# A change to a kernel

A Trainium2 kernel in raw Bass. Each change is traced through the code before it is run; then its result is given, and at the end why.

## The inputs

From the reference program:

~~~python
D_MODEL = 1024
BATCH = 1
SEQ = 256
DEPTH = 2
M_HEADS = 4
M_HEAD_DIM = 128
M_WIDTH = M_HEADS * M_HEAD_DIM
M_CONV = 4
M_CHUNK = 128
M_INIT = -1e30
ROPE_DIM = 64
ROPE_THETA = 10000.0
S_HEADS = 8
S_HEAD_DIM = ROPE_DIM
S_WIDTH = S_HEADS * S_HEAD_DIM
S_KV_RANK = 256
IDX_HEADS = 4
IDX_DIM = ROPE_DIM
IDX_TOPK_MAX = 256
S_QBLOCK = 64
DA_HEADS = 4
DA_HEAD_DIM = ROPE_DIM
DA_V_DIM = 2 * DA_HEAD_DIM
DA_WIDTH = DA_HEADS * DA_V_DIM
DA_QBLOCK = 128
N_BRANCH = 3
BRANCH_WIDTH = 512
FF_DIM = ((8 * D_MODEL + 3 * 256 - 1) // (3 * 256)) * 256
EPS = 1e-6
_SEG_SIZES = (
    2 * M_WIDTH,
    M_WIDTH,
    M_WIDTH,
    2 * M_HEADS,
    S_WIDTH,
    S_KV_RANK,
    IDX_HEADS * IDX_DIM,
    IDX_DIM,
    IDX_HEADS,
    2 * DA_HEADS * DA_HEAD_DIM,
    2 * DA_HEADS * DA_HEAD_DIM,
    DA_WIDTH,
    N_BRANCH * D_MODEL,
)
IN_COLS = sum(_SEG_SIZES)
RET_HEADS = 4
RET_QK_DIM = D_MODEL // RET_HEADS
RET_V_DIM = 2 * RET_QK_DIM
RET_V_TOTAL = RET_HEADS * RET_V_DIM
def setup_inputs(seed=0):
    out = dict(first_inputs(seed))
    for name, value in second_inputs(seed + 1).items():
        if name != "x":
            out[name + "_2"] = value
    return out
def setup_inputs(seed=0):
    import zlib
    import numpy as np
    out = dict(_drawn_inputs(seed))
    spreads = {}
    factors = {'b_gate': 2.691,
     'dsa_kv_norm_g': 3.349,
     'dsa_q_norm_g': 3.19,
     'dsa_k_norm_g': 8.0,
     'norm_ffn0_2': 3.4,
     'norm_final_2': 22.844,
     'norm_mix0_2': 4.488,
     'norm_mix1_2': 8.0,
     'norm_ffn1_2': 64.0}
    for name, (base, spread) in spreads.items():
        noise = np.random.default_rng([zlib.crc32(name.encode()), seed]).standard_normal(out[name].shape)
        drawn = base * np.exp(spread * noise) if base else spread * noise
        out[name] = __import__('jax').numpy.asarray(drawn.astype(out[name].dtype))
    for name, factor in factors.items():
        out[name] = (out[name] * factor).astype(out[name].dtype)
    return out
~~~

## The kernel

This version passes the check below. Parts that the changes do not touch are left out, as marked.

~~~python
import math
from contextlib import ExitStack
import numpy as np
import concourse.bass as bass
from concourse import mybir
F32 = mybir.dt.float32
F32R = mybir.dt.float32r
I32 = mybir.dt.int32
ALU = mybir.AluOpType
ACT = mybir.ActivationFunctionType
AX = mybir.AxisListType
P = 128
D = 1024
KT = D // P
SEQ = 256
TT = SEQ // P
DEPTH = 2
HALF = 512
# ... lines 19 to 31 left out
RH = 4
D_FF = 3584
NE = 8
# ... lines 35 to 40 stand in the diff
EXPERT_SPLIT = NE * (4 * GROUPS + 2 * len(DOWN_SPLIT))
ZF = TT * (IN_COLS - C_O)
# ... lines 43 to 55 left out
G_MIX0, G_FFN0, G_MIX1, G_FFN1, G_CW2 = 126, 134, 142, 150, 158
G_ROWS = 182
class Signal:
    def __init__(self, name, sem):
        self.name, self.sem = name, sem
        self.marked, self.seen = 0, {}
    def tick(self, n=1):
        self.marked += n
        return n
class Engine:
    def __init__(self, eng, name, points):
        self.eng, self.name = eng, name
        self.points, self.at_point = points, {}
    def next(self, sig, n=1):
        sig.seen[self.name] = sig.seen.get(self.name, 0) + n
        return sig.seen[self.name]
    def latest(self, sig):
        return sig.marked
    def point(self, name, sig):
        i = self.at_point[name, sig.name] = self.at_point.get((name, sig.name), -1) + 1
        return self.points[name][i][sig.name]
def build(nc, a, out):
    ctx = ExitStack()
    with ctx:
        def sb(name, shape, dt=F32):
            return ctx.enter_context(nc.sbuf_tensor(name, shape, dt))
        def signal(name):
            return Signal(name, ctx.enter_context(nc.semaphore(name)))
        const = sb("const", [P, K_COLS])
        gcol = sb("gcol", [P, G_ROWS])
        qk_gain = sb("qk_gain", [P, 4, DEPTH, HD])
        gateb = sb("gateb", [M_HEADS, DEPTH * 2])
        bgate = sb("bgate", [DEPTH * 6, HALF])
# ... lines 89 to 101 stand in the diff
        fin_g = ybuf[:, K2_COLS:K2_COLS + D]
        tmp = sb("tmp", [P, 4, HALF])
        msel = sb("msel", [P, 384])
        rowf = ybuf[0:M_HEADS, 4 * SEQ:12 * SEQ].rearrange("p (r t) -> p r t", t=SEQ)
        xsum = sb("xsum", [P, 4, TT])
        hsum = sb("hsum", [P, 4, 80])
# ... lines 108 to 116 left out
        cz = sb("causal2", [P, SEQ])
        top8 = sb("top8", [P, 8])
        rt = sb("rt", [P, 12, TT, NE])
        cmp = sb("cmp", [P, 2, NE * NE])
# ... lines 121 to 126 stand in the diff
            z = mx("z", [P, ZF])
            v_ext = mx("v_ext", [P, TT, M_HEADS, M_DH + 1])
            CP = KT * (SEQ + 3)
            qkbuf = mx("qkbuf", [P, CP + KT * SEQ])
# ... lines 131 to 133 left out
            pbuf = mx("pbuf", [P, 6, HALF])
# ... lines 135 to 138 left out
        with ExitStack() as ffns:
            def fx(name, shape, dt=F32R):
# ... lines 141 to 160 stand in the diff
        putT = ckvT
        ysb = xnT[:, :, :].rearrange("p (s k) t -> p s (k t)", s=2)
        R_LOGIT, R_RANK, R_M0, R_M1, R_TMP, R_MASK, R_GATE, R_SLOT = range(8)
        hb = tmp[:, 0:2, :]
        sg = tmp[:, 2:4, :]
        loaded = [signal(f"weights_loaded{i}") for i in range(RING)]
        params = signal("params_loaded")
        stored = signal("stored")
        used = signal("weights_used")
        for_act = signal("bank_for_act")
        for_dve = signal("bank_for_dve")
        act_freed = signal("act_emptied")
# ... lines 173 to 178 stand in the diff
        act_step = signal("act_step")
        dve_step = signal("dve_step")
# ... lines 181 to 185 left out
        xs_act = signal("xs_by_act")
        xs_dve = signal("xs_by_dve")
# ... lines 188 to 200 left out
        sig_act = signal("sigmoids")
        mrg_dve = signal("merged")
# ... lines 203 to 211 stand in the diff
        pick_dve = signal("pick_ready")
        late = signal("second_tables_loaded")
# ... lines 214 to 219 stand in the diff
            return w[r * 256:(r + 1) * 256, :].rearrange("(k p) c -> p k c", p=P)
        def place(n, shape):
            k, c = shape
            return ring[:, n % RING, 0:k * c].rearrange("p (k c) -> p k c", k=k)
        gates_after = dict(z=2, kv=2, mlstm=0, dsa=1, diff=1)
# ... lines 225 to 230 stand in the diff
        z_chunks = [(C_V, 512), (C_O, 512)] + [(C_SQ + 438 * i, 438) for i in range(6)]
        g_chunks = [(C_G + 512 * i, 512) for i in range(6)]
# ... lines 233 to 236 left out
        block = ctx.enter_context(nc.Block())
        @block.tensor
        def _(eng):
# ... lines 240 to 246 stand in the diff
            def take(shape):
                n = issued[0]
                issued[0] += 1
                eng.wait_ge(loaded[n % RING].sem, 16 * (n // RING + 1))
                return place(n, shape)
            def take_split(shape):
                issued[0] += 1
                n_split[0] += 1
                unit_of_split.append(issued[0] - 1)
# ... lines 256 to 261 stand in the diff
            def fill(pool):
                i = turn.get(pool, 0)
                turn[pool] = i + 1
                b = pool[i % len(pool)]
                free_bank(b)
                return b
            def hand(ins, b, who):
                sig, banks = (for_act, act_banks) if who == "act" else (for_dve, dve_banks)
                ins.then_inc(sig.sem, sig.tick())
                banks.append(b)
                last[b] = [(act_freed if who == "act" else dve_freed, sig.marked)]
            ALL = tuple(range(8))
            LOW = (0, 1, 2, 3)
            def mm(o, l, r, first, final, **kw):
                return nc.tensor.matmul(o, l, r, start=first, stop=final, **kw)
            def point(name):
                points.setdefault(name, []).append(
                    {act_freed.name: for_act.marked, dve_freed.name: for_dve.marked})
            def read(ins, units):
                if ins is not None:
                    ins.then_inc(used.sem, used.tick())
# ... lines 283 to 287 left out
            def mm3(o, l, r, first, final):
                mm(o, l(0), r(0), first, False)
                mm(o, l(0), r(1), False, False)
                return mm(o, l(1), r(0), False, final)
            def transposes(src_of, n_src, who, pool=ALL, rows=P):
                b = fill(pool)
                for i in range(n_src):
                    ins = nc.tensor.transpose(bank[b][:, i * P:i * P + rows], src_of(i), ident[0:rows, 0:rows])
                hand(ins, b, who)
                last_bank[0] = b
            def norm_transposes():
                eng.wait_ge(xs_act.sem, pe.next(xs_act))
                eng.wait_ge(xs_dve.sem, pe.next(xs_dve))
                for kp in range(4):
                    transposes(lambda i: xs[:, i % 2, (2 * kp + i // 2) * P:(2 * kp + i // 2 + 1) * P], 4,
                               "act" if kp % 2 == 0 else "dve")
            def give_low(b):
                last[b].append((x_low, x_low.marked + x_low.tick()))
                low_banks.append(b)
            def ffn_input():
                eng.wait_ge(xs_act.sem, pe.next(xs_act))
                eng.wait_ge(xs_dve.sem, pe.next(xs_dve))
                for kp in range(4):
                    transposes(lambda i: xs[:, i % 2, (2 * kp + i // 2) * P:(2 * kp + i // 2 + 1) * P], 4, "act")
# ... lines 312 to 317 stand in the diff
                eng.wait_ge(dve_freed.sem, pe.point("xnT", dve_freed))
            def token_major(w_views, n, lhs, ntile, who, pool=ALL, bias=None):
                for tt in range(TT):
                    b = fill(pool)
# ... lines 322 to 332 left out
            def chunk(n, who, bias=None):
                views = [take((4, n)), take((4, n))]
                token_major(views, n, xn_tile, KT, lambda tt: who, bias=bias)
                read_by(for_act, 2)
            def feature_major(who, tiles=4):
                views = [take((4, 512)), take((4, 512))]
                for fp in range(2):
                    b = fill(ALL)
                    for f in range(2):
                        for k in range(KT):
                            c = (2 * fp + f) * P
                            ins = mm(bank[b][:, f * SEQ:(f + 1) * SEQ], views[k // 4][:, k % 4, c:c + P],
                                     xnT[:, k, :], k == 0, k == KT - 1)
                    hand(ins, b, who)
                read_by(for_act if who == "act" else for_dve, 2)
            def to_x(lhs, ntile, units):
                bs = [fill(ALL) for _ in range(4)]
# ... lines 350 to 371 left out
            def gate_or_up(n, who, big=None):
                b = [fill(LOW), fill(LOW)]
                shape = (4, 512) if n == 512 else (8, 256)
# ... lines 375 to 403 left out
            def down_split(n, first, ends, big=None):
# ... lines 405 to 417 left out
                if ends:
                    who = "dve" if big is None else "act"
# ... lines 420 to 453 left out
            def layer(li):
# ... lines 455 to 512 left out
                for which in (0, 2):
# ... lines 514 to 521 left out
                    if which == 0:
# ... lines 523 to 528 left out
                        for j in range(6):
                            tt, _, hs = score_bank(j)
# ... lines 531 to 584 left out
            def mlstm():
# ... lines 586 to 593 left out
                eng.wait_ge(act_freed.sem, pe.point("z", act_freed))
# ... lines 595 to 608 left out
                for h in range(4):
                    eng.wait_ge(dve_freed.sem, pe.point("weights", dve_freed))
# ... lines 611 to 614 left out
                    hand(ins, b, "dve")
                eng.wait_ge(yb_dve.sem, pe.next(yb_dve))
                for half in range(2):
# ... lines 618 to 666 stand in the diff
            for tt in range(TT):
                for k in range(KT):
                    ins = mm(bank[b][:, tt * NE:(tt + 1) * NE], xn_tile(k, tt), w_rt[:, k, :], k == 0, k == KT - 1)
# ... lines 670 to 681 left out
            eng.wait_ge(dve_freed.sem, pe.point("slots", dve_freed))
            def tokens(e):
                return eng.value_load(cnt[0:1, e:e + 1], min_val=0, max_val=SEQ)
            def gather(big):
                eng.wait_ge(pick_dve.sem, pe.next(pick_dve))
                for pair in ((0, 1), (2, 3)):
                    bs = [fill(LOW) for _ in pair]
# ... lines 689 to 758 left out
        def _(eng):
# ... lines 760 to 762 left out
            def A(out, in_, func, **kw):
                return nc.scalar.activation(out, in_, func, **kw)
            def take():
                eng.wait_ge(for_act.sem, act.next(for_act))
                nth[0] += 1
                return bank[act_banks[nth[0] - 1]]
            def copy(dst, n=HALF, view=None, scale=1.0):
                b = take()
                ins = A(dst, b[:, 0:n] if view is None else view(b), ACT.Copy, scale=scale)
                return ins.then_inc(act_freed.sem, act_freed.tick())
            def roots(o, i):
                eng.wait_ge(mean_sq.sem, act.next(mean_sq))
                A(o, i, ACT.Sqrt).then_inc(root.sem, root.tick())
            def evac_features(gain, dst, pairs):
                for kp in pairs:
                    b = take()
                    for j in range(2):
                        k = 2 * kp + j
                        g = 1.0 if gain is None else gcol[:, gain + k:gain + k + 1]
                        ins = A(dst[:, k, :], b[:, j * SEQ:(j + 1) * SEQ], ACT.Copy, scale=g)
                    ins.then_inc(act_freed.sem, act_freed.tick())
            def norm_root():
                if points_x[0]:
                    eng.wait_ge(dve_freed.sem, act.point("x", dve_freed))
                points_x[0] = True
                for tt in range(TT):
# ... lines 789 to 802 stand in the diff
                A(xs[:, 1, :], x[:, 1, :], ACT.Copy, scale=xsum[:, 3, 1:2]).then_inc(xs_act.sem, xs_act.tick())
                if evacuate is None:
                    evac_features(gain, xnT, (0, 2))
                else:
                    evacuate(gain)
            nth_split = [len(unit_of_split) - EXPERT_SPLIT]
            def expert_high(units):
                for _ in range(units):
# ... lines 811 to 813 left out
                    eng.wait_ge(arrived.sem, 16 * (n // RING + 1))
                    sig, value = split_read[m - SPLITS]
                    eng.wait_ge(sig.sem, value)
                    A(split[:, m % SPLITS, 0, :], ring[:, n % RING, :], ACT.Copy).then_inc(high_act.sem, high_act.tick())
            def gated(n):
                for tt in (1, 0):
                    b = take()
                    ins = A(sg[:, tt, 0:n], b[:, 0:n], ACT.Silu)
                    ins.then_inc(act_freed.sem, act_freed.tick())
# ... lines 823 to 851 left out
            def layer(li):
# ... lines 853 to 919 left out
                for half in range(2):
# ... lines 921 to 923 left out
                    ins.then_inc(act_freed.sem, act_freed.tick())
                gates(len(left))
                eng.wait_ge(act_freed.sem, act.latest(act_freed))
                for tt in range(TT):
                    A(zc(tt, C_G, 3 * D), zc(tt, C_G, 3 * D), ACT.Sigmoid).then_inc(sig_act.sem, sig_act.tick())
# ... lines 929 to 933 left out
            eng.wait_ge(lam_dve.sem, act.next(lam_dve))
# ... lines 935 to 964 stand in the diff
            A(rt2[:, 3, :], rt2[:, 2, :], ACT.Exp).then_inc(exp2_act.sem, exp2_act.tick())
            expert_high(2)
            highs(G_FFN1)
# ... lines 968 to 970 left out
        def _(eng):
            dve = Engine(eng, "dve", points)
            V = nc.vector
            nth, nth_low, nth_split = [0], [0], [0]
            dense_splits = len(unit_of_split) - EXPERT_SPLIT
            def take():
                eng.wait_ge(for_dve.sem, dve.next(for_dve))
                nth[0] += 1
                return bank[dve_banks[nth[0] - 1]]
            def then(ins):
                ins.then_inc(dve_step.sem, dve_step.tick())
                eng.wait_ge(dve_step.sem, dve.latest(dve_step))
            def emptied(ins):
                ins.then_inc(dve_freed.sem, dve_freed.tick())
                eng.wait_ge(dve_freed.sem, dve.latest(dve_freed))
            def bc(ap, n):
                return ap.unsqueeze(len(ap.shape)).broadcast_to([*ap.shape, n])
            def mean_squares(o, i, n):
                V.tensor_scalar(o, i, 1.0 / n, EPS, ALU.mult, ALU.add).then_inc(mean_sq.sem, mean_sq.tick())
# ... lines 990 to 992 left out
            def norm_inverse():
# ... lines 994 to 997 left out
                eng.wait_ge(rstd_dve.sem, dve.latest(rstd_dve))
            def evac_features(gain):
                for kp in (1, 3):
# ... lines 1001 to 1008 left out
                    ins.then_inc(dve_freed.sem, dve_freed.tick())
            def norm(gain, evacuate=None):
                norm_inverse()
                V.tensor_scalar(xs[:, 0, :], x[:, 0, :], xsum[:, 3, 0:1], None,
                                ALU.mult).then_inc(xs_dve.sem, xs_dve.tick())
                (evacuate or evac_features)(gain)
# ... lines 1015 to 1029 stand in the diff
                for _ in range(units):
                    n, m = unit_of_split[nth_split[0]], nth_split[0]
# ... lines 1032 to 1034 left out
                    else:
                        eng.wait_ge(high_act.sem, m - dense_splits + 1)
# ... lines 1037 to 1042 stand in the diff
                        b = take()
                        o = x[:, tt, h * HALF:(h + 1) * HALF]
                        ins = V.tensor_tensor(o, b[:, :], o, ALU.add)
                        ins.then_inc(dve_freed.sem, dve_freed.tick())
                eng.wait_ge(dve_freed.sem, dve.latest(dve_freed))
            def hidden_product(n):
                eng.wait_ge(act_freed.sem, dve.point("gate", act_freed))
                for tt in (1, 0):
                    b = take()
                    ins = V.tensor_tensor(hb[:, tt, 0:n], b[:, 0:n], sg[:, tt, 0:n], ALU.mult)
                    ins.then_inc(dve_freed.sem, dve_freed.tick())
            def hidden_lows(n):
                eng.wait_ge(act_freed.sem, dve.point("turned", act_freed))
                for tt in (1, 0):
# ... lines 1057 to 1060 left out
                    V.tensor_tensor(parts[:, 1, f, c], b[:, 0:n].rearrange("p (f t) -> p f t", t=P),
                                    parts[:, 0, f, c].bitcast(F32),
                                    ALU.subtract).then_inc(hidden_low.sem, 1)
# ... lines 1064 to 1114 left out
            def rope(src, nh, tt, inverse, gain, dst=None, done=None):
# ... lines 1116 to 1129 left out
                sig = done or dve_step
# ... lines 1131 to 1152 left out
            def mlstm_rows(li):
# ... lines 1154 to 1161 left out
                f, i, B, cm = rowf[:, 1, :], rowf[:, 0, :], rowf[:, 3, :], rowf[:, 4, :]
# ... lines 1163 to 1304 left out
                eng.wait_ge(act_freed.sem, dve.point("kv", act_freed))
# ... lines 1306 to 1365 left out
            V.memset(cz[:, 0:P], 0.0)
# ... lines 1367 to 1375 stand in the diff
                u = [tmp[:, j, 0:SEQ] for j in range(4)]
                V.tensor_tensor(u[0], t1, c, ALU.mult)
# ... lines 1378 to 1422 stand in the diff
            r = [rt[:, i, :, :] for i in range(12)]
            emptied(V.tensor_copy(r[R_LOGIT], b[:, 0:16].rearrange("p (t e) -> p t e", t=TT)))
# ... lines 1425 to 1438 left out
            eng.wait_ge(mask_dve.sem, dve.latest(mask_dve))
# ... lines 1440 to 1442 left out
            V.tensor_tensor(rt2[:, 2, :], rt2[:, 1, :], rt2[:, 0, :], ALU.subtract).then_inc(diff2_dve.sem, diff2_dve.tick())
# ... lines 1444 to 1475 left out
        def _(eng):
            pool = Engine(eng, "pool", points)
            nth_split = [0]
            def weights_high(groups):
                first = nth_split[0]
                for i in range(len(groups) + 1):
                    up, dn = group_units(i, groups)
                    for _ in range(2 * up + dn):
# ... lines 1484 to 1487 left out
                        if m - SPLITS >= first:
                            sig, value = split_read[m - SPLITS]
# ... lines 1490 to 1493 left out
                eng.wait_ge(dve_freed.sem, pool.point("mixed", dve_freed))
                weights_high(groups)
        @block.sync
        def _(eng):
# ... lines 1498 to 1522 left out
            def stream(src, shape):
                nonlocal n
                if n >= RING:
                    sig, value = unit_read[n - RING]
                    eng.wait_ge(sig.sem, value)
                eng.dma_start(place(n, shape), src).then_inc(loaded[n % RING].sem, 16)
                n += 1
# ... lines 1530 to 1535 stand in the diff
            def ffn_stream(groups, wg, wu, wd):
                def part(w, c, width):
# ... lines 1538 to 1570 left out
                ffn_stream(groups1, wgu[:, 0:FF1], wgu[:, FF1:2 * FF1], a["w_down"][li])
# ... lines 1572 to 1583 stand in the diff
            eng.wait_ge(out_dve.sem, sp.next(out_dve))
            eng.dma_start(out.rearrange("b (t p) c -> p (b t) c", p=P), xs[:, :, :]).then_inc(stored.sem, stored.tick(16))
            eng.wait_ge(stored.sem, sp.next(stored, 16))
def tables():
# ... lines 1588 to 1594 left out
    for tt in range(TT):
# ... lines 1596 to 1601 left out
    row, col = np.arange(P)[:, None], np.arange(P)[None, :]
# ... lines 1603 to 1639 left out
~~~

## The check

Each version is built for the chip and then run in the instruction-level simulator with its race detector on. The run must end, and the outputs must be finite and agree with the reference within bounds. A version can fail by a data race, a semaphore race, a deadlock, NaN or inf, wrong values, a read of memory that it has not written, or a refusal by the build. The simulator fills memory that was never written with NaN and refuses most reads of bytes that still belong to an earlier tile.

## Change 1, to the kernel above

~~~diff
--- before.py
+++ after.py
@@ -35,6 +35,7 @@
 UNIT = 2048
 RING = 6
 SPLITS = 4
+HALVES = 4
 PARAMS = 24
 GROUPS = D_FF // HALF
 DOWN_SPLIT = (0, 1, 2, 3, 4, 5, 6)
@@ -89,13 +90,10 @@
         w_if = sb("w_if", [P, DEPTH, KT, 8])
         w_rt = sb("w_rt", [P, KT, NE])
         x = sb("x_resid", [P, TT, D])
-        xs = sb("xs", [P, TT, D])
-        xnT = sb("xnT", [P, KT, SEQ])
         ring = sb("ring", [P, RING, UNIT])
         iqT = sb("iqT", [P, 2, SEQ])
         ikT = sb("ikT", [P, SEQ])
         ckvT = sb("ckvT", [P, 2, SEQ])
-        kv = xs
         ybuf = sb("ybuf", [P, 3 * 4 * SEQ])
         yT = ybuf[:, :].rearrange("p (b f t) -> p b f t", b=3, f=4)
         table2 = ybuf[:, 0:K2_COLS]
@@ -121,6 +119,11 @@
         rt2 = sb("rt2", [P, 6, TT])
         cnt = sb("cnt", [P, NE + 1], I32)
         route = sb("route", [P, 2, TT, NE + 1])
+        with ExitStack() as room:
+            oT_high = room.enter_context(nc.sbuf_tensor("oT_high", [P, 2 * KT, SEQ], F32R))
+        xs = sb("xs", [P, TT, D])
+        xnT = sb("xnT", [P, KT, SEQ])
+        kv = xs
         with ExitStack() as mixers:
             def mx(name, shape):
                 return mixers.enter_context(nc.sbuf_tensor(name, shape, F32))
@@ -141,20 +144,29 @@
                 return ffns.enter_context(nc.sbuf_tensor(name, shape, dt))
             parts = fx("parts", [P, 2, KT + 4, SEQ])
             split = fx("split", [P, SPLITS, 2, UNIT])
+        def overlay(name, skip, shape, dt=F32):
+            with ExitStack() as room:
+                if skip:
+                    room.enter_context(nc.sbuf_tensor(name + "_skip", [P, skip // 4], F32))
+                return room.enter_context(nc.sbuf_tensor(name, shape, dt))
+        K = 1024
+        xparts = overlay("xparts", 0, [P, 2, KT, SEQ], F32R)
+        halves = overlay("halves", 24 * K, [P, HALVES, 2, UNIT // 2], F32R)
+        rw = overlay("ret_weights", 16 * K, [P, RH, 384])
+        rg = overlay("ret_gate", 56 * K, [P, RH, TT, HALF])
+        oT_low = overlay("oT_low", 56 * K, [P, 2 * KT, SEQ], F32R)
+        rv = overlay("ret_v", 72 * K, [P, TT, 4 * HALF])
+        yparts = overlay("yparts", 56 * K, [P, 2, KT, SEQ], F32R)
+        cC = overlay("conv_c", 72 * K, [P, KT, SEQ])
+        cu = overlay("conv_u", 80 * K, [P, KT, SEQ])
         bank = [ctx.enter_context(nc.psum_tensor(f"bank{i}", [P, HALF], F32)) for i in range(8)]
         zt = z[:, :].rearrange("p (t c) -> p t c", t=TT)
         def zc(tt, col, n):
             return zt[:, tt, col - C_O:col - C_O + n]
         ident = const[:, K_ID:K_ID + P]
         ones = const[:, K_ONE:K_ONE + P]
-        qT2 = z[:, 0:4096].rearrange("p (f t) -> p f t", t=SEQ)
-        rv = z[:, 4096:8192].rearrange("p (t c) -> p t c", t=TT)
-        rg = z[:, 8192:12288].rearrange("p (t c) -> p t c", t=TT)
-        oT2 = qT2
-        cB = z[:, 0:2048].rearrange("p (f t) -> p f t", t=SEQ)
-        cC = z[:, 2048:4096].rearrange("p (f t) -> p f t", t=SEQ)
-        upad = z[:, 4096:4096 + KT * (SEQ + 2)].rearrange("p (f t) -> p f t", t=SEQ + 2)
-        cyT = z[:, 8192:10240].rearrange("p (f t) -> p f t", t=SEQ)
+        rq = xs[:, :, :].rearrange("p s (k t) -> p (s k) t", t=SEQ)
+        rk = xnT
         pick = table2[:, 0:512].rearrange("p (t s) -> p t s", t=TT)
         pickg = table2[:, 512:1024].rearrange("p (t s) -> p t s", t=TT)
         hT = table2[:, 1024:2048].rearrange("p (t f c) -> p t f c", t=2, f=4)
@@ -173,6 +185,8 @@
         dve_freed = signal("dve_emptied")
         high_made = signal("weights_high")
         high_act = signal("expert_weights_high")
+        half_high = signal("half_unit_high")
+        half_low = signal("half_unit_low")
         low_made = signal("weights_low")
         x_low = signal("inputs_low")
         hidden_low = signal("hidden_low")
@@ -203,9 +217,9 @@
         lam_dve = signal("lambda_sums")
         lam_act = signal("lambda_exps")
         ret_dve = signal("retention_rotated")
-        rsilu_act = signal("retention_gate")
         rets_dve = signal("retention_scaled")
-        conv2_dve = signal("conv2_out")
+        y_high = signal("conv2_out_high")
+        y_low = signal("conv2_out_low")
         mask_dve = signal("routing_mask")
         diff2_dve = signal("routing_difference")
         exp2_act = signal("routing_exp")
@@ -214,6 +228,7 @@
         out_dve = signal("output_ready")
         low_banks, unit_of_split = [], []
         act_banks, dve_banks, points, unit_read, split_read = [], [], {}, [], []
+        unit_of_half, half_read, half_free = [], [], []
         def unit_k(w, col, n, kh):
             return w[kh * HALF:(kh + 1) * HALF, col:col + n].rearrange("(k p) c -> p k c", p=P)
         def unit_r(w, r):
@@ -225,6 +240,13 @@
         def place_split(m, shape):
             k, c = shape
             return [split[:, m % SPLITS, i, 0:k * c].rearrange("p (k c) -> p k c", k=k) for i in range(2)]
+        def half_of(n, j, by_column):
+            if by_column:
+                return place(n, (KT, 256))[:, :, j * P:(j + 1) * P]
+            return ring[:, n % RING, j * (UNIT // 2):(j + 1) * (UNIT // 2)]
+        def place_half(h, by_column):
+            whole = [halves[:, h % HALVES, i, :] for i in range(2)]
+            return [w.rearrange("p (k c) -> p k c", k=KT) for w in whole] if by_column else whole
         def group_units(i, groups):
             up = (2 if groups[i][1] == HALF else 1) if i < len(groups) else 0
             return up, groups[i - 1][1] // 256 if i else 0
@@ -240,7 +262,9 @@
             pe = Engine(eng, "pe", points)
             issued = [0]
             n_split = [0]
+            n_half = [0]
             hidden_at = [0]
+            inputs_at = [0]
             last = {}
             turn = {}
             last_bank = [None]
@@ -256,6 +280,25 @@
                 unit_read.append((low_made, n_split[0]))
                 eng.wait_ge(low_made.sem, n_split[0])
                 return place_split(n_split[0] - 1, shape)
+            def new_stage():
+                half_free.extend(split_read[max(m for m in range(n_split[0]) if m % SPLITS == h // 2)]
+                                 for h in range(HALVES))
+            def take_half(j, by_column):
+                if j == 0:
+                    issued[0] += 1
+                h = n_half[0]
+                n_half[0] += 1
+                unit_of_half.append((issued[0] - 1, j, by_column))
+                if len(half_free) <= h:
+                    half_free.append(half_read[h - HALVES])
+                if j == 1:
+                    unit_read.append((half_low, h + 1))
+                eng.wait_ge(half_low.sem, h + 1)
+                return place_half(h, by_column)
+            def half_done(ins=None, sig=None):
+                if ins is not None:
+                    ins.then_inc(used.sem, used.tick())
+                half_read.append((sig or used, (sig or used).marked))
             def free_bank(b):
                 for sig, token in last.pop(b, []):
                     eng.wait_ge(sig.sem, token)
@@ -312,6 +355,60 @@
                     point("input")
                     give_low(last_bank[0])
                 eng.wait_ge(x_low.sem, x_low.marked)
+            def input_split():
+                eng.wait_ge(xs_act.sem, pe.next(xs_act))
+                eng.wait_ge(xs_dve.sem, pe.next(xs_dve))
+                for kp in range(4):
+                    transposes(lambda i: xs[:, i % 2, (2 * kp + i // 2) * P:(2 * kp + i // 2 + 1) * P], 4, "act")
+                    point("input")
+                    give_low(last_bank[0])
+                inputs_at[0] = x_low.marked - 3
+            def input_ready(k):
+                if inputs_at[0] and k % 2 == 0:
+                    eng.wait_ge(x_low.sem, inputs_at[0] + k // 2)
+                if k == KT - 1:
+                    inputs_at[0] = 0
+            def feature_split(who):
+                b = fill(ALL)
+                for f in range(2):
+                    w = take_half(f, True)
+                    for k in range(KT):
+                        input_ready(k)
+                        ins = mm3(bank[b][:, f * SEQ:(f + 1) * SEQ], lambda i: w[i][:, k, :],
+                                  lambda i: xparts[:, i, k, :], k == 0, k == KT - 1)
+                    if f == 0:
+                        half_done(ins)
+                hand(ins, b, who)
+                half_done(sig=for_act if who == "act" else for_dve)
+            def chunk_split(who):
+                b = [fill(ALL) for _ in range(TT)]
+                for k2 in range(KT // 2):
+                    w = [v.rearrange("p (k c) -> p k c", k=2) for v in take_half(k2 % 2, False)]
+                    ins = [mm3(bank[b[tt]][:, :], lambda i: xparts[:, i, k, tt * P:(tt + 1) * P],
+                               lambda i: w[i][:, k % 2, :], k == 0, k == KT - 1)
+                           for tt in range(TT) for k in (2 * k2, 2 * k2 + 1)]
+                    if k2 < KT // 2 - 1:
+                        half_done(ins[-1])
+                hand(ins[1], b[0], who)
+                hand(ins[3], b[1], who)
+                half_done(sig=for_act)
+            def to_x_split(lhs, ntile, ready):
+                bs = [fill(ALL) for _ in range(4)]
+                for k in range(ntile):
+                    ready(k)
+                    w = take_half(k % 2, False)
+                    for tt in range(TT):
+                        for h in range(2):
+                            ins = mm3(bank[bs[2 * tt + h]][:, :], lambda i: lhs(i, k, tt),
+                                      lambda i: w[i][:, h * HALF:(h + 1) * HALF], k == 0, k == ntile - 1)
+                            if k == ntile - 1:
+                                hand(ins, bs[2 * tt + h], "dve")
+                    if k < ntile - 1:
+                        half_done(ins)
+                    else:
+                        half_done(sig=for_dve)
+                point("x")
+                point("mixed")
             def xnT_wait():
                 point("xnT")
                 eng.wait_ge(act_freed.sem, pe.point("xnT", act_freed))
@@ -618,49 +715,65 @@
                     transposes(lambda i: yb[:, i % 2, (2 * half + i // 2) * P:(2 * half + i // 2 + 1) * P], 4, "act")
             for li in range(DEPTH):
                 layer(li)
-            norm_transposes()
-            xnT_wait()
-            for _ in range(4):
-                feature_major("dve")
+            new_stage()
+            input_split()
             for _ in range(8):
-                chunk(512, "act")
-            point("ret_v")
+                feature_split("dve")
+            chunk_split("act")
             eng.wait_ge(ret_dve.sem, pe.next(ret_dve, 8))
             for h in range(RH):
                 b = fill(ALL)
                 for o, s, t0, n in ((0, 0, 0, SEQ), (SEQ, 1, P, P)):
                     for k in range(2):
-                        ins = mm(bank[b][:, o:o + n], qT2[:, 8 + 2 * h + k, s * P:(s + 1) * P],
-                                 qT2[:, 2 * h + k, t0:t0 + n], k == 0, k == 1)
+                        ins = mm(bank[b][:, o:o + n], rk[:, 2 * h + k, s * P:(s + 1) * P],
+                                 rq[:, 2 * h + k, t0:t0 + n], k == 0, k == 1)
                 hand(ins, b, "dve")
                 point("ret_w")
+            for _ in range(3):
+                chunk_split("act")
+            point("ret_v")
+            chunk_split("act")
+            point("ret_g")
             eng.wait_ge(act_freed.sem, pe.point("ret_v", act_freed))
             for h in range(RH):
                 eng.wait_ge(dve_freed.sem, pe.point("ret_w", dve_freed))
                 b = fill(ALL)
-                ins = mm(bank[b][:, :], pbuf[:, h, 0:P], rv[:, 0, h * HALF:(h + 1) * HALF], True, True)
+                ins = mm(bank[b][:, :], rw[:, h, 0:P], rv[:, 0, h * HALF:(h + 1) * HALF], True, True)
                 hand(ins, b, "act")
                 b = fill(ALL)
-                mm(bank[b][:, :], pbuf[:, h, P:SEQ], rv[:, 0, h * HALF:(h + 1) * HALF], True, False)
-                ins = mm(bank[b][:, :], pbuf[:, h, SEQ:384], rv[:, 1, h * HALF:(h + 1) * HALF], False, True)
+                mm(bank[b][:, :], rw[:, h, P:SEQ], rv[:, 0, h * HALF:(h + 1) * HALF], True, False)
+                ins = mm(bank[b][:, :], rw[:, h, SEQ:384], rv[:, 1, h * HALF:(h + 1) * HALF], False, True)
                 hand(ins, b, "act")
             point("ret_o")
-            eng.wait_ge(rets_dve.sem, pe.next(rets_dve))
-            for fp in range(8):
-                transposes(lambda i: rv[:, i % 2, (2 * fp + i // 2) * P:(2 * fp + i // 2 + 1) * P], 4, "act")
-            point("ret_oT")
-            eng.wait_ge(act_freed.sem, pe.point("ret_oT", act_freed))
-            to_x(lambda k, tt: oT2[:, k, tt * P:(tt + 1) * P], 16, 8)
+            def turn_o(h):
+                eng.wait_ge(rets_dve.sem, pe.next(rets_dve))
+                for fp in (2 * h, 2 * h + 1):
+                    transposes(lambda i: rv[:, i % 2, (2 * fp + i // 2) * P:(2 * fp + i // 2 + 1) * P], 4, "act")
+                    point("input")
+                    give_low(last_bank[0])
+            for h in range(1, RH):
+                chunk_split("act")
+                point("ret_g")
+                turn_o(h - 1)
+            o_at = x_low.marked - 2 * (RH - 1) + 1
+            def o_ready(k):
+                if k == 4:
+                    turn_o(RH - 1)
+                if k % 2 == 0:
+                    eng.wait_ge(x_low.sem, o_at + k // 2)
+            to_x_split(lambda i, k, tt: (oT_high, oT_low)[i][:, k, tt * P:(tt + 1) * P], 2 * KT, o_ready)
             ffn_input()
             ffn(groups2)
-            norm_transposes()
-            xnT_wait()
-            for part, who in (("C", "act"), ("h", "dve"), ("B", "act")):
-                for _ in range(2):
-                    feature_major(who)
-                point("conv2 " + part)
-            eng.wait_ge(conv2_dve.sem, pe.next(conv2_dve))
-            to_x(lambda k, tt: cyT[:, k, tt * P:(tt + 1) * P], KT, 4)
+            new_stage()
+            input_split()
+            for part, who in (("C", "act"), ("h", "dve"), ("B", "dve")):
+                for _ in range(4):
+                    feature_split(who)
+                    point("conv2 " + part)
+            def y_ready(k):
+                if k % 2 == 0:
+                    eng.wait_ge(y_low.sem, k // 2 + 1)
+            to_x_split(lambda i, k, tt: yparts[:, i, k, tt * P:(tt + 1) * P], KT, y_ready)
             norm_transposes()
             xnT_wait()
             b = fill(ALL)
@@ -789,14 +902,28 @@
                     ins = A(xs[:, tt, :], x[:, tt, :], ACT.Square, accum_out=xsum[:, 0, tt:tt + 1])
                 ins.then_inc(squares.sem, squares.tick())
                 roots(xsum[:, 2, :], xsum[:, 1, :])
-            def highs(gain):
+            def highs(gain, dst=parts):
                 for kp in range(4):
                     b = take()
                     for j in range(2):
                         k = 2 * kp + j
-                        ins = A(parts[:, 0, k, :], b[:, j * SEQ:(j + 1) * SEQ], ACT.Copy,
+                        ins = A(dst[:, 0, k, :], b[:, j * SEQ:(j + 1) * SEQ], ACT.Copy,
                                 scale=gcol[:, gain + k:gain + k + 1])
                     ins.then_inc(act_freed.sem, act_freed.tick())
+            nth_half = [0]
+            def half_highs(count):
+                for _ in range(count):
+                    h = nth_half[0]
+                    nth_half[0] += 1
+                    n, j, by_column = unit_of_half[h]
+                    eng.wait_ge(loaded[n % RING].sem, 16 * (n // RING + 1))
+                    sig, value = half_free[h]
+                    eng.wait_ge(sig.sem, value)
+                    A(place_half(h, by_column)[0], half_of(n, j, by_column),
+                      ACT.Copy).then_inc(half_high.sem, half_high.tick())
+            def input_highs(gain):
+                half_highs(2)
+                highs(gain, xparts)
             def norm(gain, evacuate=None):
                 norm_root()
                 eng.wait_ge(rstd_dve.sem, act.next(rstd_dve))
@@ -935,30 +1062,54 @@
             A(lam[:, 1, :], lam[:, 0, :], ACT.Exp).then_inc(lam_act.sem, lam_act.tick())
             for li in range(DEPTH):
                 layer(li)
-            norm(G_MIX0)
-            for c in range(8):
-                dst = rv if c < 4 else rg
-                for tt in range(TT):
-                    copy(dst[:, tt, (c % 4) * HALF:(c % 4 + 1) * HALF])
-            eng.wait_ge(act_freed.sem, act.latest(act_freed))
-            for tt in range(TT):
-                ins = A(rg[:, tt, :], rg[:, tt, :], ACT.Silu)
-            ins.then_inc(rsilu_act.sem, rsilu_act.tick())
+            half_highs(2)
+            norm(G_MIX0, input_highs)
+            half_highs(16)
+            def v_or_g(dst, func):
+                half_highs(4)
+                for tt in range(TT):
+                    b = take()
+                    ins = A(dst(tt), b[:, :], func)
+                    ins.then_inc(act_freed.sem, act_freed.tick())
+            def o_highs():
+                for _ in range(2):
+                    b = take()
+                    fp = nth_o[0]
+                    nth_o[0] += 1
+                    A(oT_high[:, 2 * fp:2 * fp + 2, :].rearrange("p f t -> p (f t)"), b[:, :],
+                      ACT.Copy).then_inc(act_freed.sem, act_freed.tick())
+            nth_o = [0]
+            for h in range(RH):
+                v_or_g(lambda tt: rv[:, tt, h * HALF:(h + 1) * HALF], ACT.Copy)
+            v_or_g(lambda tt: rg[:, 0, tt, :], ACT.Silu)
             for h in range(RH):
                 bs = [take(), take()]
                 for tt in range(TT):
                     A(rv[:, tt, h * HALF:(h + 1) * HALF], bs[tt][:, :], ACT.Copy)
-                    ins = A(tmp[:, tt, :], bs[tt][:, :], ACT.Square, accum_out=hsum[:, 0, tt * 4 + h:tt * 4 + h + 1])
+                    ins = A(tmp[:, tt, :], bs[tt][:, :], ACT.Square, accum_out=hsum[:, 0, 2 * h + tt:2 * h + tt + 1])
                     ins.then_inc(act_freed.sem, act_freed.tick())
                 eng.wait_ge(act_freed.sem, act.latest(act_freed))
             roots(hsum[:, 2, 0:8], hsum[:, 1, 0:8])
-            evac_features(None, oT2, range(8))
+            for h in range(1, RH):
+                v_or_g(lambda tt: rg[:, h, tt, :], ACT.Silu)
+                o_highs()
+            half_highs(4)
+            o_highs()
+            half_highs(8)
             norm(G_FFN0, highs)
             ffn_act(groups2)
-            norm(G_MIX1)
-            for dst in (cC, cB):
-                for c in range(4):
-                    copy(dst[:, 2 * c:2 * c + 2, :].rearrange("p f t -> p (f t)"))
+            half_highs(2)
+            norm(G_MIX1, input_highs)
+            for c in range(4):
+                half_highs(2)
+                copy(cC[:, 2 * c:2 * c + 2, :].rearrange("p f t -> p (f t)"))
+            half_highs(8)
+            for c in range(4):
+                half_highs(2)
+                eng.wait_ge(dve_freed.sem, act.point("conv2 B", dve_freed))
+                A(yparts[:, 0, 2 * c:2 * c + 2, :], cC[:, 2 * c:2 * c + 2, :],
+                  ACT.Copy).then_inc(y_high.sem, y_high.tick())
+            half_highs(4)
             norm(G_FFN1)
             expert_high(2)
             eng.wait_ge(diff2_dve.sem, act.next(diff2_dve))
@@ -1015,15 +1166,15 @@
             def first_lows(gain):
                 weights_low(1)
                 lows(gain)
-            def lows(gain):
+            def lows(gain, dst=parts):
                 for kp in range(4):
                     eng.wait_ge(act_freed.sem, dve.point("input", act_freed))
                     b = bank[low_banks[nth_low[0]]]
                     nth_low[0] += 1
                     for j in range(2):
                         k = 2 * kp + j
-                        ins = V.scalar_tensor_tensor(parts[:, 1, k, :], b[:, j * SEQ:(j + 1) * SEQ],
-                                                     gcol[:, gain + k:gain + k + 1], parts[:, 0, k, :].bitcast(F32),
+                        ins = V.scalar_tensor_tensor(dst[:, 1, k, :], b[:, j * SEQ:(j + 1) * SEQ],
+                                                     gcol[:, gain + k:gain + k + 1], dst[:, 0, k, :].bitcast(F32),
                                                      ALU.mult, ALU.subtract)
                     ins.then_inc(x_low.sem, 1)
             def weights_low(units):
@@ -1037,6 +1188,20 @@
                     V.tensor_tensor(split[:, m % SPLITS, 1, :], ring[:, n % RING, :],
                                     split[:, m % SPLITS, 0, :].bitcast(F32),
                                     ALU.subtract).then_inc(low_made.sem, low_made.tick())
+            nth_half = [0]
+            def half_lows(count):
+                for _ in range(count):
+                    h = nth_half[0]
+                    nth_half[0] += 1
+                    n, j, by_column = unit_of_half[h]
+                    high, low = place_half(h, by_column)
+                    eng.wait_ge(half_high.sem, h + 1)
+                    V.tensor_tensor(low, half_of(n, j, by_column), high.bitcast(F32),
+                                    ALU.subtract).then_inc(half_low.sem, half_low.tick())
+            def input_lows(gain):
+                half_lows(2)
+                lows(gain, xparts)
+                half_lows(2)
             def add_to_x(tiles=(0, 1)):
                 for tt in tiles:
                     for h in range(2):
@@ -1367,9 +1532,10 @@
             then(V.tensor_copy(cz[:, P:SEQ], const[:, K_DIAG:K_DIAG + P]))
             for li in range(DEPTH):
                 layer(li)
-            norm(G_MIX0)
+            norm(G_MIX0, input_lows)
             eng.wait_ge(late.sem, dve.next(late, 32))
             for i in range(8):
+                half_lows(1)
                 b = take()
                 t1, t2 = b[:, 0:SEQ], b[:, SEQ:HALF]
                 c, s = table2[:, K_COSR:K_COSR + SEQ], table2[:, K_SINR:K_SINR + SEQ]
@@ -1378,45 +1544,77 @@
                 V.tensor_tensor(u[1], t2, s, ALU.mult)
                 V.tensor_tensor(u[2], t1, s, ALU.mult)
                 emptied(V.tensor_tensor(u[3], t2, c, ALU.mult))
-                V.tensor_tensor(qT2[:, 2 * i, :], u[0], u[1], ALU.subtract)
-                V.tensor_tensor(qT2[:, 2 * i + 1, :], u[2], u[3], ALU.add).then_inc(ret_dve.sem, ret_dve.tick())
+                o = (rq, rk)[i // RH]
+                f = 2 * (i % RH)
+                V.tensor_tensor(o[:, f, :], u[0], u[1], ALU.subtract)
+                V.tensor_tensor(o[:, f + 1, :], u[2], u[3], ALU.add).then_inc(ret_dve.sem, ret_dve.tick())
                 eng.wait_ge(ret_dve.sem, dve.latest(ret_dve))
+                half_lows(1)
+            half_lows(4)
             for h in range(RH):
                 b = take()
                 d = table2[:, K_DECAY + h * 384:K_DECAY + (h + 1) * 384]
-                ins = V.tensor_tensor(pbuf[:, h, 0:384], b[:, 0:384], d, ALU.mult)
+                ins = V.tensor_tensor(rw[:, h, :], b[:, 0:384], d, ALU.mult)
                 ins.then_inc(dve_freed.sem, dve_freed.tick())
+            half_lows(16)
             eng.wait_ge(act_freed.sem, dve.point("ret_o", act_freed))
             mean_squares(hsum[:, 1, 0:8], hsum[:, 0, 0:8], HALF)
             then(inverse_root(hsum, slice(0, 8)))
-            eng.wait_ge(rsilu_act.sem, dve.next(rsilu_act))
-            for tt in range(TT):
-                for h in range(RH):
+            def gate_o(h):
+                eng.wait_ge(act_freed.sem, dve.point("ret_g", act_freed))
+                for tt in range(TT):
                     o = rv[:, tt, h * HALF:(h + 1) * HALF]
-                    ins = V.scalar_tensor_tensor(o, o, hsum[:, 3, tt * 4 + h:tt * 4 + h + 1], rg[:, tt, h * HALF:(h + 1) * HALF],
-                                                 ALU.mult, ALU.mult)
-            ins.then_inc(rets_dve.sem, rets_dve.tick())
+                    ins = V.scalar_tensor_tensor(o, o, hsum[:, 3, 2 * h + tt:2 * h + tt + 1],
+                                                 rg[:, h, tt, :], ALU.mult, ALU.mult)
+                ins.then_inc(rets_dve.sem, rets_dve.tick())
+            def o_lows(h):
+                for fp in (2 * h, 2 * h + 1):
+                    eng.wait_ge(act_freed.sem, dve.point("input", act_freed))
+                    b = bank[low_banks[nth_low[0]]]
+                    nth_low[0] += 1
+                    f = slice(2 * fp, 2 * fp + 2)
+                    V.tensor_tensor(oT_low[:, f, :].rearrange("p f t -> p (f t)"), b[:, :],
+                                    oT_high[:, f, :].rearrange("p f t -> p (f t)").bitcast(F32),
+                                    ALU.subtract).then_inc(x_low.sem, 1)
+            for h in range(1, RH):
+                gate_o(h - 1)
+                half_lows(4)
+                o_lows(h - 1)
+            gate_o(RH - 1)
+            half_lows(4)
+            o_lows(RH - 1)
+            half_lows(8)
             add_to_x()
             norm(G_FFN0, first_lows)
             ffn_dve(groups2)
             add_to_x((1, 0))
-            norm(G_MIX1)
-            V.memset(upad[:, :, 0:2], 0.0)
-            eng.wait_ge(act_freed.sem, dve.point("conv2 C", act_freed))
+            norm(G_MIX1, input_lows)
+            half_lows(8)
             for c in range(4):
+                half_lows(1)
                 b = take()
-                ins = V.tensor_tensor(upad[:, 2 * c:2 * c + 2, 2:SEQ + 2], b[:, :].rearrange("p (f t) -> p f t", f=2),
-                                      cC[:, 2 * c:2 * c + 2, :], ALU.mult)
-                ins.then_inc(dve_freed.sem, dve_freed.tick())
-            eng.wait_ge(dve_freed.sem, dve.latest(dve_freed))
-            for f in range(KT):
-                w = [gcol[:, G_CW2 + j * KT + f:G_CW2 + j * KT + f + 1] for j in range(3)]
-                o = cyT[:, f, :]
-                then(V.tensor_scalar(o, upad[:, f, 0:SEQ], w[0], None, ALU.mult))
-                for j in (1, 2):
-                    then(V.scalar_tensor_tensor(o, upad[:, f, j:j + SEQ], w[j], o, ALU.mult, ALU.add))
-            eng.wait_ge(act_freed.sem, dve.point("conv2 B", act_freed))
-            V.tensor_tensor(cyT, cyT, cB, ALU.mult).then_inc(conv2_dve.sem, conv2_dve.tick())
+                eng.wait_ge(act_freed.sem, dve.point("conv2 C", act_freed))
+                pair = slice(2 * c, 2 * c + 2)
+                emptied(V.tensor_tensor(cu[:, pair, :], b[:, :].rearrange("p (f t) -> p f t", f=2), cC[:, pair, :],
+                                        ALU.mult))
+                for f in (2 * c, 2 * c + 1):
+                    w = [gcol[:, G_CW2 + j * KT + f:G_CW2 + j * KT + f + 1] for j in range(3)]
+                    then(V.tensor_scalar(cC[:, f, :], cu[:, f, :], w[2], None, ALU.mult))
+                    for j in (1, 0):
+                        o = cC[:, f, 2 - j:SEQ]
+                        then(V.scalar_tensor_tensor(o, cu[:, f, 0:SEQ - 2 + j], w[j], o, ALU.mult, ALU.add))
+                half_lows(1)
+            for c in range(4):
+                pair = slice(2 * c, 2 * c + 2)
+                b = take()
+                V.tensor_tensor(cC[:, pair, :], b[:, :].rearrange("p (f t) -> p f t", f=2), cC[:, pair, :],
+                                ALU.mult).then_inc(dve_freed.sem, dve_freed.tick())
+                eng.wait_ge(dve_freed.sem, dve.latest(dve_freed))
+                half_lows(2)
+                eng.wait_ge(y_high.sem, c + 1)
+                V.tensor_tensor(yparts[:, 1, pair, :], cC[:, pair, :], yparts[:, 0, pair, :].bitcast(F32),
+                                ALU.subtract).then_inc(y_low.sem, y_low.tick())
+            half_lows(4)
             add_to_x()
             norm(G_FFN1)
             b = take()
@@ -1530,6 +1728,9 @@
             def columns(w, col, width=512):
                 for kh in range(2):
                     stream(unit_k(w, col, width, kh), (4, width))
+            def pairs_of(w, col, count):
+                for i in range(count):
+                    stream(w[:, col + 256 * i:col + 256 * (i + 1)].rearrange("(k p) c -> p k c", p=P), (8, 256))
             def rows_of(w, count, first=0):
                 for r in range(first, first + count):
                     stream(unit_r(w, r), (2, 1024))
@@ -1572,12 +1773,13 @@
             eng.wait_ge(mrg_dve.sem, DEPTH)
             eng.dma_start(table2, a["tables2"]).then_inc(late.sem, late.tick(16))
             eng.dma_start(fin_g, a["norm_final_2"].partition_broadcast(P)).then_inc(late.sem, late.tick(16))
-            for c in range(12):
+            pairs_of(a["ret_w_in_2"], 0, 8)
+            for c in range(4, 12):
                 columns(a["ret_w_in_2"], 512 * c)
             rows_of(a["ret_w_out_2"], 8)
             ffn_stream(groups2, a["ffn_w_gate_2"], a["ffn_w_up_2"], a["ffn_w_down_2"])
-            for c in (2, 3, 4, 5, 0, 1):
-                columns(a["conv_w_in_2"], 512 * c)
+            for col in (D, 2 * D, 0):
+                pairs_of(a["conv_w_in_2"], col, 4)
             rows_of(a["conv_w_out_2"], 4)
             for e in range(NE):
                 ffn_stream(groups2, a["moe_w_gate_2"][e], a["moe_w_up_2"][e], a["moe_w_down_2"][e])
~~~

### Trace

1. Hunks in order.
- Constants: `HALVES = 4`.
- Allocation: `xs`, `xnT` and `kv` move after a freed `oT_high` (16 x 256 F32R). `overlay` adds `xparts`, `halves`, `rw`, `rg`, `oT_low`, `rv`, `yparts`, `cC`, `cu`. `rq` and `rk` become views of `xs` and `xnT`.
- Semaphores: `half_high`, `half_low`, `y_high`, `y_low` in; `rsilu_act`, `conv2_dve` out.
- Helpers: `half_of`, `place_half`, `new_stage`, `take_half`, `half_done`.
- PE: `input_split`, `feature_split`, `chunk_split`, `to_x_split`; retention and conv reordered.
- ACT: `half_highs`, `v_or_g`, `o_highs`. DVE: `half_lows`, `gate_o`, `o_lows`, conv without padding.
- Sync: `pairs_of` streams (8, 256) units.

2. Overlay map, from the base of `parts`. `parts` is 2x12x256x4 = 24 KiB and `split` is 4x2x2048x4 = 64 KiB, 88 KiB in all. `xparts` is 0-16, `rw` (4x384x4 = 6 KiB) 16-22, `halves` 24-56, `rg` and `oT_low` 56-72, `rv` 72-88, `yparts` 56-72, `cC` 72-80, `cu` 80-88. Nothing goes past 88 KiB, so the peak does not grow. `oT_high` is 16 KiB, exactly `xs` (8) plus `xnT` (8). Live overlaps to test: `rg`/`oT_low` and `oT_high`/`rq`,`rk`.

3. Half slots. Half h sits at 24+8(h%4) KiB; split slot m%4 is 16 KiB wide, so halves 0,1 lie in slot 0 and 2,3 in slot 1. `new_stage` uses `m % SPLITS == h // 2`, which matches. Does the second stage start on a multiple of 4? The first uses 8x2 + 8x4 + 16 = 64 halves and the second 12x2 + 8 = 32. The second `extend` therefore fills `half_free[64..67]` with slots 0 to 3. Closed.

4. Indexing. `half_of(n, j, True)` gives [P,8,128], as does `place_half`. For (4,512) units, j selects k = 2j, 2j+1; `chunk_split` takes j = k2 % 2 and indexes `k % 2`. At k2=3 that is unit 1, j=1, k=6,7. For (2,1024) units j = k % 2 is one row block. Column pairs for i=0..3 are the query heads, i=4..7 the key heads, matching `(rq, rk)[i // RH]`.

5. Ring reuse. `unit_read.append((half_low, h + 1))` occurs once per unit, at j=1. DVE reaches h+1 only after `half_high` h+1, so both readers of the unit are done. ACT waits on `loaded` before any read, and no later load on that slot can start before `half_low`. Each new semaphore has one incrementing engine.

6. Retention half counts. ACT: 2+2+16 = 20, then 5x4 = 40, 3x4 = 52, +4 = 56, +8 = 64. DVE: 4, loop 8x2 = 20, +4 = 24, +16 = 40, +12 = 52, +4, +8 = 64. PE uses 64. The totals agree.

7. Can the retention order deadlock? Feature i reads halves 2i, 2i+1; DVE has made 4+2i before trip i, and its first `half_lows(1)` needs half 2i read, which PE marks by `used` at f == 0. Trip 7 uses halves 14, 15 and ends with 20 made. The first chunk takes 16-19. ACT's first `v_or_g` makes 20-23 after that chunk is read; DVE's `half_lows(4)` follows, then scores. PE scores need only `ret_dve` 8. PE chunks 2 to 5 take 20-35 while DVE runs `half_lows(16)`. For h=1, PE uses 36-39 (made), ACT makes 40-43, and DVE runs `gate_o(0)` before waiting for them. No cycle.

8. The tail is tighter: `o_ready(4)` issues `turn_o(3)` inside `to_x_split`. PE at k=0..3 uses halves 48-51 (52 made). `turn_o(3)` waits for `gate_o(3)`, which DVE issues before `half_lows(4)`. ACT's `half_highs(4)` for 52-55 needs k=0..3 read, already issued. Then `o_highs`, and DVE `o_lows(3)` before `half_lows(8)`; k=12 waits `o_at + 6`, the first of head 3. `o_at = marked - 6 + 1` is head 0's first value. The four output banks plus two transpose banks are six consecutive slots of the eight-bank rotation, so no held bank is refilled. Closed.

9. Does `oT_low` destroy a live gate? Both give head h the 4 KiB at 56+4h. `gate_o(h)` reads `rg[h]`, increments `rets_dve`; PE transposes, ACT evacuates, and DVE waits `dve.point("input", act_freed)` before `o_lows(h)`. ACT's later `rg[h+1]` write is at different bytes. Ordered by completion semaphores.

10. Does `oT_high` overwrite `rq` or `rk` too early? ACT writes it after taking a transpose bank; the Trainium skill's TensorE page says MATMULs complete in program order, and the scores precede those transposes. The next write of `xs` is in `norm_root`, which waits point `"x"`, now appended by `to_x_split` after its four hands. Similarly `rq` is first written after a feature bank is taken, behind the transposes of `xs`.

11. `rv` is overwritten by ACT only after both banks of head h are taken, and the second bank's last matmul is the last reader. `hsum` columns are `2 * h + tt` in both ACT and DVE. `ret_g` has four points and `gate_o` four waits; `ret_w` likewise four.

12. Bank starts. In `feature_split` the second group's start clears the bank's written bits, as the PSUM page says, but the first group is already final and its data stays. `chunk_split` interleaves groups in different banks. `mm3` starts only on its first product. DVE reads a low bank after `act_freed`, and PE refills after `x_low`, so ACT, DVE and PE do not meet in it.

13. Freed counters. Points compare `for_dve.marked` with `dve_freed`. Every DVE take gives one tick: `emptied` in the retention rotation loop and the first conv loop, one in scores, one in the B loop. ACT's `v_or_g`, `o_highs`, `highs` and `copy` also give one per take. Take order on ACT (4 inputs, 4 v, g0, 8 outputs, then g and 2 transposes per head, lastly 2 transposes) equals PE's hand order.

14. Conv counts. ACT: 4, +8 = 12, +8 = 20, +8 = 28, +4 = 32. DVE: 4, 12, 20, 28, 32. In the h loop trip c uses halves 8+2c, 9+2c with 12+2c made. In the B loop, ACT needs halves 16+2c, 17+2c read, which PE does without waiting for y; then ACT waits the multiply, writes `yparts` high, and DVE waits `y_high` c+1. The final four highs need k=0..3, released by `y_low` 1 and 2. No cycle.

15. Conv values. Is the lost zero padding replaced? w[2] covers all 256; j=1 adds `cu[0:255]` to `cC[1:256]`; j=0 adds `cu[0:254]` to `cC[2:256]`. That is the same causal filter. Overwriting `cC` follows `emptied`, which waits for its read. Columns D, 2D, 0 are the former chunks (2,3), (4,5), (0,1).

16. Return to `split`: pool waits `"mixed"`, appended after all output matmuls; expert highs on ACT follow `norm(G_FFN1)` and hence `"x"`. F32R tiles are written as F32R, and GpSimd gets no PSUM operand. Omitted lines 108-116 might name `xs` early; nothing printed shows it.

17. Weighing: no fault survives. The riskiest new access is the `oT_low` write over `rg`, closed by `eng.wait_ge(act_freed.sem, dve.point("input", act_freed))`; next is `turn_o(RH - 1)` inside the output product, closed by `gate_o(RH - 1)` standing before `half_lows(4)`. The forecast is a pass, with residual doubt in omitted lines.

Verdict before the run: it passes the check (chance of passing: 87 in 100).

### Result

The version passed the check. It also gave the right result on a Trainium2 chip.

## Why change 1 passed

A near version failed with a data race:

~~~text
RaceCondition: Single-core race (core 0)
WRITE(oT_high) without proper synchronization with prior op READ(xparts) which is PE instruction #3838, but this WRITE is only synchronized with PE instructions through #3826.
Prior Instruction I-4603 :  PE Matmult out=[dt.float32@bank0_set:[[512, 128], [1, 512]]] in=[dt.float32r@halves_set+1024:[[8192, 128], [1, 512]], dt.float32r@xparts_set+128:[[4096, 128], [1, 128]]] start_tensor_calc=False stop_tensor_calc=False tile_size=(128, 128) tile_position=(0, 0) 
[cut]
~~~

From that version to this one (the hunks that bear on the fault; 5 others are left out):

~~~diff
--- before.py
+++ after.py
@@ -121,5 +121,5 @@
         route = sb("route", [P, 2, TT, NE + 1])
         with ExitStack() as room:
-            oT_low = room.enter_context(nc.sbuf_tensor("oT_low", [P, 2 * KT, SEQ], F32R))
+            oT_high = room.enter_context(nc.sbuf_tensor("oT_high", [P, 2 * KT, SEQ], F32R))
         xs = sb("xs", [P, TT, D])
         xnT = sb("xnT", [P, KT, SEQ])
@@ -153,7 +153,7 @@
         xparts = overlay("xparts", 0, [P, 2, KT, SEQ], F32R)
         halves = overlay("halves", 24 * K, [P, HALVES, 2, UNIT // 2], F32R)
-        oT_high = overlay("oT_high", 0, [P, 2 * KT, SEQ], F32R)
         rw = overlay("ret_weights", 16 * K, [P, RH, 384])
-        rg = overlay("ret_gate", 56 * K, [P, TT, 4 * HALF])
+        rg = overlay("ret_gate", 56 * K, [P, RH, TT, HALF])
+        oT_low = overlay("oT_low", 56 * K, [P, 2 * KT, SEQ], F32R)
         rv = overlay("ret_v", 72 * K, [P, TT, 4 * HALF])
         yparts = overlay("yparts", 56 * K, [P, 2, KT, SEQ], F32R)
@@ -1093,5 +1092,5 @@
             roots(hsum[:, 2, 0:8], hsum[:, 1, 0:8])
             for h in range(1, RH):
-                v_or_g(rg, h, ACT.Silu)
+                v_or_g(lambda tt: rg[:, h, tt, :], ACT.Silu)
                 o_highs()
             half_highs(4)
@@ -1567,5 +1566,5 @@
                     o = rv[:, tt, h * HALF:(h + 1) * HALF]
                     ins = V.scalar_tensor_tensor(o, o, hsum[:, 3, 2 * h + tt:2 * h + tt + 1],
-                                                 rg[:, tt, h * HALF:(h + 1) * HALF], ALU.mult, ALU.mult)
+                                                 rg[:, h, tt, :], ALU.mult, ALU.mult)
                 ins.then_inc(rets_dve.sem, rets_dve.tick())
             def o_lows(h):
~~~

The easiest place to break is the early evacuation of the retention outputs. `o_highs` for one head runs while PE still issues `chunk_split("act")` for later gates, and each such chunk reads `xparts`.

The near version had `oT_high = overlay("oT_high", 0, ...)`, on the same 16 KiB as `xparts`. Its message reports WRITE(oT_high) synchronized only through PE #3826, against the READ(xparts) of PE #3838. That matmul's operands, `halves_set+1024` and `xparts_set+128`, fit the opening half of a chunk: k = 0, second token tile, low weights. Waiting for a transpose bank orders only PE work up to that transpose, not the next chunk.

Here `room.enter_context(nc.sbuf_tensor("oT_high", ...))` gives `oT_high` the bytes that `xs` and `xnT` take next. Their last PE readers are the `rk`/`rq` score products, issued before the transposes that ACT waits for. The Trainium skill's TensorE page states that MATMULs complete in program order.

`oT_low` then moves onto `rg`. That is safe because `rg` is laid out by head, so `rg[:, h, tt, :]` and head h of `oT_low` share one 4 KiB piece, and `gate_o` reads it before `o_lows` overwrites it. The old `rg` layout under this `oT_low` was not run.

The deciding rule is the race detector's, given in the message: a write must be ordered after every earlier read of its bytes.

The trace in hindsight. The forecast was right. Steps 2 and 10 decided it: the byte map keeps `oT_high` (on `xs` and `xnT`) away from `xparts` at 0-16 KiB, and the scores precede the transposes. Step 9 closed `oT_low` over `rg`. The trace never asked which later chunks still read `xparts`, the hazard in the near run; its map closes that only implicitly. Recounted, 64 and 32 halves, `o_at + 6` at k = 12 and the 88 KiB of the overlay map hold. Step 16 rested on left-out lines for any early use of `xs`; the pass settles that doubt for the simulator, and the correct chip run shows a right result there.

To carry over. When a change starts writing an output while later chunks of the same phase are still being issued, list every later reader of the overlaid bytes, and check that the semaphore waited on covers the last of them, not just the producer of the data.
